# A change to a kernel

A Trainium2 kernel in raw Bass. Each change is traced through the code before it is run; then its result is given, and at the end why.

## The inputs

From the reference program:

~~~python
D_MODEL = 2048
BATCH = 1
SEQ = 256
DEPTH = 1
D_MIX = D_MODEL
D_LRU = D_MIX // 2
D_RWKV = D_MIX - D_LRU
LRU_HEADS = 8
LRU_HEAD_DIM = D_LRU // LRU_HEADS
CONV_WIDTH = 4
LRU_C = 8.0
RWKV_HEAD_DIM = 64
RWKV_HEADS = D_RWKV // RWKV_HEAD_DIM
DECAY_LORA = 64
AAA_LORA = 64
GATE_LORA = 160
RWKV_COLS = 3 * D_RWKV + DECAY_LORA + AAA_LORA + GATE_LORA
IN_COLS = 2 * D_LRU + RWKV_COLS
PEER_HEADS = 8
PEER_NKEYS = 128
PEER_EXPERTS = PEER_NKEYS * PEER_NKEYS
PEER_DQ = 256
PEER_DHALF = PEER_DQ // 2
PEER_TOPK = 16
PEER_BLOCK = 128
NORM_EPS = 1e-6
GN_EPS = 64e-5
kernel_name = "hybrid_rglru_rwkv7_peer"
~~~

The reference program's inputs, by name, type and shape:

~~~text
x: float32 [1, 256, 2048]
norm1_g: float32 [1, 2048]
w_in: float32 [1, 2048, 5408]
conv_w: float32 [1, 4, 1024]
conv_b: float32 [1, 1024]
lru_wa: float32 [1, 8, 128, 128]
lru_ba: float32 [1, 1024]
lru_wi: float32 [1, 8, 128, 128]
lru_bi: float32 [1, 1024]
lru_lambda: float32 [1, 1024]
rwkv_mu: float32 [1, 3360]
rwkv_w0: float32 [1, 1024]
rwkv_w2: float32 [1, 64, 1024]
rwkv_a0: float32 [1, 1024]
rwkv_a2: float32 [1, 64, 1024]
rwkv_g2: float32 [1, 160, 1024]
rwkv_k_k: float32 [1, 1024]
rwkv_k_a: float32 [1, 1024]
rwkv_r_k: float32 [1, 16, 64]
rwkv_lnx_w: float32 [1, 1024]
rwkv_lnx_b: float32 [1, 1024]
w_out: float32 [1, 2048, 2048]
norm2_g: float32 [1, 2048]
peer_wq: float32 [1, 2048, 2048]
peer_keys: float32 [1, 8, 2, 128, 128]
peer_u: float32 [1, 16384, 2048]
peer_v: float32 [1, 16384, 2048]
normf_g: float32 [2048]
~~~

## The kernel

This version passes the check below. Parts that the changes do not touch are left out, as marked.

~~~python
from contextlib import ExitStack
import numpy as np
import concourse.bass as bass
from concourse import mybir
F32 = mybir.dt.float32
F32R = mybir.dt.float32r
U32 = mybir.dt.uint32
BF16 = mybir.dt.bfloat16
ALU = mybir.AluOpType
ACT = mybir.ActivationFunctionType
AX_X = mybir.AxisListType.X
P = 128
SEQ = 256
NT2 = SEQ // P
D = 2048
KC = D // P
PIECE = 1024
D_LRU = 1024
CT = D_LRU // P
LORA_TILES = 3
GROUPS = 4
# ... lines 22 to 25 left out
NR = 5
# ... lines 27 to 38 left out
def w_in_order():
# ... lines 40 to 43 left out
    for g in range(1, GROUPS):
        order += group(g) + lru[3 * (g - 1):3 * g]
    return order + lru[9:]
ORDER = w_in_order()
N_IN = len(ORDER)
N_OUT = KC
N_Q = KC
# ... lines 51 to 53 left out
T_OUT = N_IN
T_Q = T_OUT + N_OUT
T_U = T_Q + N_Q
T_V = T_U + N_U
# ... lines 58 to 73 left out
N_GATHER = 6
V_RAWS, V_HIS = 4, 3
V_FIRST, V_EVERY = 10, 6
# ... lines 77 to 82 stand in the diff
RWKV_JOBS = ["zw", "za", "gate", "ss", "kb", "bsum", "vt", "bt", "kt",
             "m1_0", "m1_1", "m3_0", "m3_1", "m2_0", "m2_1"]
for _lv in range(1, 6):
    RWKV_JOBS += [f"y{_lv}_0", f"y{_lv}_1"]
    for _half in range(2):
        RWKV_JOBS += [f"{_kind}{_lv}_{_half}" for _kind in (("t", "tt") if _lv < 5 else ("tt",))]
RWKV_JOBS += ["r0", "yc0", "st0", "sa0", "r1", "st1", "sa1", "r2", "yc1", "st2", "sa2", "r3", "sa3"]
RWKV_JOBS += ["yt"]
def psum_plan():
# ... lines 92 to 95 left out
    for g in range(GROUPS):
# ... lines 97 to 106 left out
    for c in range(CT):
# ... lines 108 to 110 left out
    for t in range(N_Q):
        names.append(("tile", T_Q + t, (T_Q + t) % 2))
        names.append(("sub", t, 2 + t % 4))
    for t in range(N_U):
        names.append(("tile", T_U + t, t % NR))
# ... lines 116 to 119 left out
    for name, i, bank in names:
# ... lines 121 to 126 left out
    for (name, i), (bank, _) in PLAN.items():
# ... lines 128 to 132 left out
def hybrid_layer_kernel(nc, a, out):
    ctx = ExitStack()
    with ctx:
        sems = {}
        def sem(name):
            if name not in sems:
                sems[name] = ctx.enter_context(nc.semaphore(name))
            return sems[name]
# ... lines 141 to 150 left out
        lo = [at(f"lo{i}", [P, PIECE], F32R, raw_at + 4 * PIECE * i) for i in range(NR)]
        hi = [place(f"hi{i}", [P, PIECE], F32R) for i in range(NR)]
        hT_at = base[0]
        hT = place("hT", [P, 2, KC, SEQ], F32R)
        hT_hi, hT_lo = hT[:, 0], hT[:, 1]
# ... lines 156 to 162 left out
        xpad = at("xpad", [P, SEQ + 3], F32, idx_at + 1024)
        diag = [at(f"diag{i}", [P, P], F32, idx_at + o) for i, o in enumerate((448, 2080))]
        mshift_at = base[0]
        mshift = [place(f"mshift{i}", [P, 1 + SEQ]) for i in range(2)]
# ... lines 167 to 171 left out
        def ar(name, first, shape, dt=F32):
            assert first + int(np.prod(shape[1:])) * (2 if dt == BF16 else 4) // 4 <= ARENA_F, name
            return at(name, shape, dt, ARENA + 4 * first)
# ... lines 175 to 189 left out
        wai = nx("wai", [P, 2, CT, P])
        xc = nx("xc", [P, CT, SEQ])
        gate = nx("gate", [P, CT, SEQ])
        yR_hi = nx("yR_hi", [P, CT, SEQ], F32R)
# ... lines 194 to 199 stand in the diff
        inv_at = f[0]
        iP = nx("iP", [P, 2, SEQ])
        kk = nx("kk", [P, 2, SEQ])
# ... lines 203 to 241 left out
        TK = TOPK_TILE * SEQ
        qT = [ar(f"qT{i}", TK + i * SEQ, [P, SEQ]) for i in range(2)]
# ... lines 244 to 319 left out
        raw_in = [sem(f"raw_in{i}") for i in range(NR)]
        hi_done, lo_done, mm_done = sem("hi_done"), sem("lo_done"), sem("mm_done")
        block = ctx.enter_context(nc.Block())
        def col(name, i=0, n=1):
            first = COLS[name][0] + i
            return cols[:, first:first + n]
# ... lines 326 to 331 left out
        omu, oka, psp = idxT[:, 0, 0:27], idxT[:, 0, 32:40], idxT[:, 0, 40:48]
        sp = [idxT[:, 0, 48 + 8 * i:56 + 8 * i] for i in range(7)]
        def bank(name, i):
            return ps[:, PLAN[name, i][0]]
        def freed(name, i):
            return free[PLAN[name, i][0]]
        def wait_full(eng, name, i):
            b, n = PLAN[name, i]
            if name == "tile":
                eng.wait_ge(mm_done, 2 * i + 2)
            else:
                eng.wait_ge(full[b], FULLS[name, i])
        def wait_free(eng, name, i):
            b, n = PLAN[name, i]
            if n:
                eng.wait_ge(free[b], n)
        def wait_read(eng, name, i):
            b, n = PLAN[name, i]
            eng.wait_ge(free[b], n + 1)
        def wait_raw(eng, n, it=0, step=2 * NR):
            eng.wait_ge(raw_in[n % NR], it * (16 * step // NR) + 16 * (n // NR + 1))
        def wait_slot(eng, n, it=0, step=2 * NR):
            eng.wait_ge(mm_done, it * step + (n - NR + 1))
# ... lines 355 to 357 left out
        def dest(t):
            kind, c = ORDER[t]
            if kind == "lora":
                return lora[:, c]
            return rkv[(c // 2) % 2][:, "rkv".index(kind), c % 2]
        @block.sync
        def _(sync):
            xv = a["x"].rearrange("o (t p) d -> p (o t) d", p=P)
            for t in range(NT2):
                for q in range(2):
                    part = slice(PIECE * q, PIECE * q + PIECE)
                    sync.dma_start(x_sb[:, t, part], xv[:, t, part]).then_inc(sem(f"x_in{t}_{q}"), 16)
# ... lines 370 to 372 left out
            def load(n, src):
                if n >= NR:
                    sync.wait_ge(mm_done, n - NR + 1)
                sync.dma_start(raw[n % NR][:, :], src).then_inc(raw_in[n % NR], 16)
# ... lines 377 to 389 left out
            def load_v(k):
                i, half = k // 2, k % 2
                cols_v = slice(PIECE * half, PIECE * half + N_V_COLS[half])
                sync.wait_ge(mm_done, 2 * T_V + max(k - 2 * V_RAWS + 1, 0))
# ... lines 394 to 413 left out
            sync.wait_ge(mm_done, 2 * T_V - 4)
            for g in range(N_FIRST):
                load_one_i(g)
            sync.wait_ge(mm_done, 2 * T_V)
# ... lines 418 to 444 left out
        def _(pool):
            pool.wait_ge(mm_done, 2)
# ... lines 447 to 451 left out
            pool.wait_ge(mm_done, 6)
# ... lines 453 to 459 left out
            pool.wait_ge(mm_done, 12)
# ... lines 461 to 465 left out
            pool.wait_ge(sem("yR_lo"), GROUPS)
# ... lines 467 to 484 left out
            def cast_rows(c):
                if c < N_CAST:
                    pool.wait_ge(mm_done, 2 * T_V - 4 + c // 2)
# ... lines 488 to 539 left out
        def _(act):
            def mark(ins, name, value):
                ins.then_inc(sem(name), 1)
                act.wait_ge(sem(name), value)
            def hi_piece(n, it=0, step=2 * NR):
# ... lines 545 to 547 left out
                nc.scalar.activation(hi[n % NR][:, :], raw[n % NR][:, :], ACT.Copy).then_inc(hi_done, 1)
            def norm_root(i):
                act.wait_ge(sem("ssq_done"), i)
                nc.scalar.activation(sd, ssq, ACT.Sqrt, scale=1.0 / D, bias=eps_c).then_inc(
# ... lines 552 to 559 left out
            def turned_hi(job, gain):
                for j in range(8):
                    wait_full(act, job, j)
                    for c in range(2):
                        ins = nc.scalar.activation(hT_hi[:, 2 * j + c], bank(job, j)[
                            :, c * SEQ:(c + 1) * SEQ], ACT.Copy, scale=col(gain, 2 * j + c))
# ... lines 566 to 568 left out
            for t in range(NT2):
# ... lines 570 to 574 left out
                nc.scalar.activation(sd[:, t:t + 1], ssq[:, t:t + 1], ACT.Sqrt, scale=1.0 / D,
                                     bias=eps_c).then_inc(sem("row_root"), 1)
            hi_piece(0)
            hi_piece(1)
            act.wait_ge(sem("cols_in"), 16)
# ... lines 580 to 600 stand in the diff
                if t:
                    result(t - 1)
# ... lines 603 to 609 stand in the diff
                        sem("lora_act"), 1)
                if t == 6:
                    act.wait_ge(sem("lam_abs"), 1)
                    nc.scalar.activation(sp[1], sp[0], ACT.Exp, scale=-1.0).then_inc(sem("lam_exp"), 1)
                    act.wait_ge(sem("lam_u"), 1)
                    nc.scalar.activation(sp[3], sp[2], ACT.Ln).then_inc(sem("lam_ln"), 1)
            for g in range(GROUPS):
                marks = list(MARKS[g])
                def m(step):
                    if step in ROOM[g]:
                        tile(marks.pop(0))
# ... lines 621 to 623 left out
                for c in range(2):
                    ins = nc.scalar.activation(
                        w65[:, 4 * c:4 * c + 4, 1:65],
                        bank("zw", g)[:, c * SEQ:(c + 1) * SEQ].rearrange("p (k t) -> p k t", t=CHUNK),
                        ACT.Tanh, scale=0.5, bias=hw0[:, 2 * g + c:2 * g + c + 1])
                ins.then_inc(freed("zw", g), 1)
                wait_full(act, "za", g)
                for c in range(2):
                    ins = nc.scalar.activation(aT[:, c], bank("za", g)[:, c * SEQ:(c + 1) * SEQ],
                                               ACT.Tanh, scale=0.5, bias=ha0[:, 2 * g + c:2 * g + c + 1])
                ins.then_inc(freed("za", g), 1)
                wait_full(act, "gate", g)
                nc.scalar.activation(gT[:, :, :].rearrange("p c t -> p (c t)"), bank("gate", g),
                                     ACT.Copy).then_inc(freed("gate", g), 1)
                act.wait_ge(sem("scan_done"), g + 1)
                nc.scalar.activation(iP[:, :, :].rearrange("p c (k t) -> p (c k) t", t=CHUNK),
                                     P65[:, :, 1:65], ACT.Exp, scale=0.5 * EXPM).then_inc(
                    sem("ip_done"), 1)
                act.wait_ge(sem("ip_done"), g + 1)
                nc.scalar.activation(P65[:, :, :], P65[:, :, :], ACT.Exp, scale=-0.5 * EXPM).then_inc(
# ... lines 644 to 650 left out
                for name, dst in (("vt", Vt), ("bt", Bt), ("kt", Kt)):
                    wait_full(act, name, g)
                    nc.scalar.activation(dst[:, :, :, :].rearrange("p c k t -> p (c k t)"),
                                         bank(name, g), ACT.Copy).then_inc(freed(name, g), 1)
                m(4)
                for lv in range(1, 6):
                    for half in range(2):
                        for name, dst in (("t", Tm), ("tt", TT)):
# ... lines 659 to 662 left out
                            nc.scalar.activation(
                                dst[:, 4 * half:4 * half + 4].rearrange("p a b -> p (a b)"),
                                bank(job, g)[:, 0:4 * CHUNK], ACT.Copy).then_inc(freed(job, g), 1)
                for c in range(4):
                    rows = slice(64 * (c % 2), 64 * (c % 2) + 64)
                    wait_full(act, f"r{c}", g)
                    nc.scalar.activation(Rm[rows, :, :].rearrange("p a b -> p (a b)"),
                                         bank(f"r{c}", g)[rows, 0:256], ACT.Copy).then_inc(
# ... lines 671 to 679 left out
                nc.scalar.activation(yR_hi[:, 2 * g:2 * g + 2, :], yT[:, :, :], ACT.Copy).then_inc(
# ... lines 681 to 686 left out
            act.wait_ge(sem("yR_lo"), GROUPS)
            for c in range(CT):
# ... lines 689 to 691 left out
                nc.scalar.activation(li[:, c], bank("lru", c)[:, SEQ:2 * SEQ], ACT.Tanh, scale=0.5,
                                     bias=hbi[:, c:c + 1]).then_inc(freed("lru", c), 1)
# ... lines 694 to 709 left out
            for h in range(2):
                act.wait_ge(sem("yL_f32"), h + 1)
                nc.scalar.activation(lru_part(yL_hi, h), lru_part(lt, h), ACT.Copy).then_inc(
# ... lines 713 to 716 left out
            for t in range(NT2):
# ... lines 718 to 723 left out
                nc.scalar.activation(sd[:, t:t + 1], ssq[:, t:t + 1], ACT.Sqrt, scale=1.0 / D,
                                     bias=eps_c).then_inc(sem("row_root"), 1)
            turned_hi("x2", "g2")
            def scores_out(t):
                wait_full(act, "sub", t)
                nc.scalar.activation(sub[:, :, t, :], bank("sub", t)[:, 0:2 * P].rearrange(
                    "p (a b) -> p a b", a=2), ACT.Copy).then_inc(freed("sub", t), 1)
            for t in range(N_Q):
                hi_piece(2 * (T_Q + t) + 2)
                hi_piece(2 * (T_Q + t) + 3)
                if t >= 2:
# ... lines 735 to 741 stand in the diff
            def scores_in(i, part=slice(0, SEQ)):
                wait_full(act, "tile", T_U + i)
                nc.scalar.activation(Zq[:, i // 4, part, i % 4], bank("tile", T_U + i)[:, part],
                                     ACT.Copy).then_inc(sem("z_in"), 1)
            for i in range(N_U):
                if i < N_U - 1:
                    hi_piece(2 * (T_U + i) + 2)
                    hi_piece(2 * (T_U + i) + 3)
# ... lines 750 to 763 left out
                if i == U_FIRST:
                    for q in range(3):
                        wait_full(act, "idx", q)
                        nc.scalar.activation(idxT[:, q], bank("idx", q)[:, 0:SEQ], ACT.Copy).then_inc(
                            freed("idx", q), 1)
            def v_hi(k):
# ... lines 770 to 772 left out
                act.wait_ge(mm_done, 2 * T_V + max(k - 2 * V_HIS + 1, 0))
                nc.scalar.activation(vhi[i % V_HIS][:, cols_v], vraw[i % V_RAWS][:, cols_v],
                                     ACT.Copy).then_inc(hi_done, 1)
            def one_hot_jt(g):
                wait_jcast(act, g)
                if g < N_FIRST:
                    act.wait_ge(mm_done, 2 * T_V - 3 + g // 2)
                elif g < N_FIRST + 2:
                    act.wait_ge(mm_done, 2 * T_V)
# ... lines 782 to 788 left out
            def gates_in(g):
                act.wait_ge(sem("gates_made"), g + 1)
                nc.scalar.activation(
                    Zq[:, :, TOK4 * g:TOK4 * g + TOK4, :].rearrange(
                        "p q t k -> p q (t k)").rearrange("p q (k t) -> p q k t", k=4),
                    gate_bank(g).rearrange("p (t q k) -> p q k t", t=TOK4, k=4), ACT.Copy).then_inc(
                    sem("gates_placed"), 1)
            def weights_turned(t):
                act.wait_ge(sem("wT_out"), t + 1)
                nc.scalar.activation(wT[:, t], sum_bank(t)[:, 0:P], ACT.Copy).then_inc(
# ... lines 799 to 803 left out
            wait_read(act, "tile", T_U + N_U - 1)
            scores_in(N_U - 1, LAST_TOKENS[1])
            for s in range(N_TOK4 + S_LAG + 1):
                if s % 2 == 0 and N_FIRST <= s + 1 < N_TOK4:
                    one_hot_jt(s + 1)
                if s % 2 and 3 <= s <= N_TOK4 + 1:
                    b = (s - 3) // 2
                    act.wait_ge(sem("picks_summed"), 2 * b + 2)
                    nc.scalar.activation(wgt[:, 8 * b:8 * b + 8], wgt[:, 8 * b:8 * b + 8],
                                         ACT.Gelu_apprx_tanh).then_inc(sem("gelu_done"), 1)
# ... lines 814 to 821 left out
            def act_hi(q, part=slice(0, 4)):
                if q >= 2:
                    act.wait_ge(mm_done, 2 * T_V + 8 * (q - 1))
                nc.scalar.activation(
                    a_hi[q % 2][:, part, :].rearrange("p k (g t) -> p k g t", t=TOK4),
                    Zq[:, q].rearrange("p t k -> p (t k)").rearrange(
                        "p (g k t) -> p k g t", k=4, t=TOK4)[:, part], ACT.Copy).then_inc(
# ... lines 829 to 864 left out
        def _(dve):
# ... lines 866 to 871 left out
            def mark(ins, name, value):
                ins.then_inc(sem(name), 1)
                dve.wait_ge(sem(name), value)
            def out_of(ins, name, i):
                ins.then_inc(freed(name, i), 1)
                wait_read(dve, name, i)
            def lo_piece(n, it=0, step=2 * NR):
                dve.wait_ge(hi_done, it * step + (n + 1))
                V.tensor_tensor(lo[n % NR][:, :], raw[n % NR][:, :], hi[n % NR][:, :].bitcast(F32),
                                ALU.subtract).then_inc(lo_done, 1)
# ... lines 882 to 884 left out
            def stt(o, i0, s, i1, op0, op1):
                return V.scalar_tensor_tensor(out=o, in0=i0, scalar=s, in1=i1, op0=op0, op1=op1)
# ... lines 887 to 896 left out
            def turned_lo(job, gain):
                for j in range(8):
# ... lines 899 to 903 left out
                    ins.then_inc(freed(job, j), 1)
# ... lines 905 to 929 left out
            ts(omu, colr("mu"), -1.0, 1.0, ALU.mult, ALU.add)
# ... lines 931 to 936 left out
            mark(ins, "identb_done", 1)
            def result(t):
                kind, c = ORDER[t]
                if kind == "xb":
                    wait_read(dve, "tile", t)
                    link(ts(xc[:, c], xpad[:, 3:3 + SEQ], col("conv_w", 3 * CT + c), col("conv_b", c),
                            ALU.mult, ALU.add))
                    link(stt(xc[:, c], xpad[:, 2:2 + SEQ], col("conv_w", 2 * CT + c), xc[:, c],
                             ALU.mult, ALU.add))
                    link(stt(xc[:, c], xpad[:, 1:1 + SEQ], col("conv_w", CT + c), xc[:, c],
                             ALU.mult, ALU.add))
                    mark(stt(xc[:, c], xpad[:, 0:SEQ], col("conv_w", c), xc[:, c],
# ... lines 949 to 958 stand in the diff
                    result(t - 1)
            for t in range(9):
                tile(t)
                if t == 4:
                    dve.wait_ge(sem("lora_act"), 2)
                    mark(ts(lora[:, 1:3], lora[:, 1:3], 0.5, 0.5, ALU.mult, ALU.add), "lora_done", 1)
                if t == 6:
                    link(ts(sp[5], colr("lam"), -1.0, None, ALU.mult))
                    mark(V.tensor_tensor(sp[0], colr("lam"), sp[5], ALU.max), "lam_abs", 1)
                    dve.wait_ge(sem("lam_exp"), 1)
                    mark(ts(sp[2], sp[1], 1.0, None, ALU.add), "lam_u", 1)
# ... lines 970 to 975 left out
                    link(stt(sp[4], sp[5], 0.0, sp[4], ALU.max, ALU.add))
# ... lines 977 to 988 left out
            for g in range(GROUPS):
                marks = list(MARKS[g])
# ... lines 991 to 1010 left out
                mark(V.tensor_copy(sq[:, :, :].rearrange("p c (k i) -> p (c k) i", i=64),
# ... lines 1012 to 1020 left out
                for c in range(2):
                    ins = stt(rk[:, c], R[:, c], cg("r_k", c), k2[:, c], ALU.mult, ALU.mult)
                mark(ins, "rk_done", g + 1)
                m(2)
                wait_full(dve, "kb", g)
                out_of(V.tensor_tensor(kk[:, :, :].rearrange("p c t -> p (c t)"),
# ... lines 1027 to 1029 left out
                mark(V.tensor_tensor(bt[:, :, :], bb[:, :, :], iP[:, :, :], ALU.mult), "bk_done", g + 1)
                dve.wait_ge(sem("p_done"), g + 1)
                link(stt(ARt[:, 0].rearrange("p c (k t) -> p (c k) t", t=CHUNK),
                         kk[:, :, :].rearrange("p c (k t) -> p (c k) t", t=CHUNK), -1.0,
                         P65[:, :, 0:64], ALU.mult, ALU.mult))
                mark(V.tensor_tensor(ARt[:, 1].rearrange("p c (k t) -> p (c k) t", t=CHUNK),
                                     R.rearrange("p c (k t) -> p (c k) t", t=CHUNK),
                                     P65[:, :, 1:65], ALU.mult), "ar_done", g + 1)
                m(3)
# ... lines 1039 to 1044 stand in the diff
                    return V.tensor_tensor(
                        dst, bank(job, g).rearrange("p (n w q) -> p n w q", n=4, w=2),
                        mU.unsqueeze(1).broadcast_to([P, 4, 2, CHUNK]), ALU.mult)
                for par in range(2):
# ... lines 1049 to 1052 left out
                    out_of(masked(f"m1_{par}", L1[:, mine]), f"m1_{par}", g)
                    wait_full(dve, f"m3_{par}", g)
                    out_of(V.tensor_tensor(
                        Tm[:, mine, :], bank(f"m3_{par}", g)[:, 0:4 * CHUNK].rearrange(
                            "p (n q) -> p n q", n=4), mask_b(m0, 4), ALU.mult), f"m3_{par}", g)
                    V.tensor_tensor(Tm[:, mine, :], Tm[:, mine, :], mask_b(idc[:, :], 4), ALU.add)
                    mark(V.tensor_tensor(TT[:, mine, :], TT[:, mine, :], mask_b(idc[:, :], 4), ALU.add),
                         "first_inverse", 2 * g + par + 1)
# ... lines 1061 to 1067 stand in the diff
                        wait_full(dve, job, g)
                        out_of(V.tensor_tensor(Ym[:, 4 * half:4 * half + 4],
                                               bank(job, g)[:, 0:4 * CHUNK].rearrange(
                                                   "p (a q) -> p a q", a=4),
                                               mask_b(masks[:, 3 + lv], 4), ALU.mult), job, g)
                    if lv < 3:
                        lo_piece(2 * mid + 1 + lv)
                    if lv == 3:
                        result(mid - 1)
                for c in range(4):
# ... lines 1078 to 1084 left out
                    out_of(V.tensor_copy(SA[rows, c // 2].rearrange("p a b -> p (a b)"),
                                         bank(f"sa{c}", g)[rows, 0:256]), f"sa{c}", g)
                    if c < 3:
                        wait_full(dve, f"st{c}", g)
                        out_of(V.tensor_tensor(ST[(c + 1) % 2][:, :, :],
# ... lines 1090 to 1092 left out
                    if c % 2:
# ... lines 1094 to 1097 left out
                        link(V.tensor_reduce(gsum[:, t], yp, AX_X, ALU.add))
                        out_of(stt(yd, gsum[:, t].unsqueeze(2).broadcast_to([P, 4, 64]), -1.0 / 64, yp,
                                   ALU.mult, ALU.add), f"yc{t}", g)
                        link(V.tensor_tensor(ysq[:, :, :], yd, yd, ALU.mult))
                        mark(V.tensor_reduce(gvar[:, t], ysq[:, :, :], AX_X, ALU.add),
                             "gvar_done", 2 * g + t + 1)
                    m(6 + c)
                    if c == 2:
# ... lines 1106 to 1111 stand in the diff
                             cg("lnb", c), ALU.mult, ALU.add)
                out_of(ins, "yt", g)
                link(V.tensor_tensor(yT[:, :, :], yT[:, :, :], bon[:, :, :], ALU.add))
                mark(V.tensor_tensor(yT[:, :, :], yT[:, :, :], gT[:, :, :], ALU.mult), "y_f32", g + 1)
                dve.wait_ge(sem("yR_hi"), g + 1)
                mark(V.tensor_tensor(yR_lo[:, 2 * g:2 * g + 2, :], yT[:, :, :],
                                     yR_hi[:, 2 * g:2 * g + 2, :].bitcast(F32), ALU.subtract),
                     "yR_lo", g + 1)
            result(N_IN - 1)
# ... lines 1121 to 1124 left out
            for h in range(2):
                wait_read(dve, "lru", LRU_HALF[h][-1])
                link(stt(lru_part(li, h), lru_part(li, h), 1.0, lru_part(xc, h), ALU.add, ALU.mult))
            lo_out(4, 5)
            for h in range(2):
                dve.wait_ge(sem("la_lt_done"), h + 1)
                link(V.tensor_tensor(lru_part(lr, h), lru_part(la, h), lru_part(la, h), ALU.mult))
# ... lines 1132 to 1139 stand in the diff
                lo_out(8 + 2 * h, 8 + 2 * h)
                for c in LRU_HALF[h]:
                    link(V.tensor_tensor_scan(lr[:, c], la[:, c], li[:, c], 0.0, ALU.mult, ALU.add))
                    if c == LRU_HALF[h][1]:
                        lo_out(9 + 2 * h, 9 + 2 * h)
                mark(V.tensor_tensor(lru_part(lt, h), lru_part(lr, h), lru_part(gate, h), ALU.mult),
# ... lines 1146 to 1153 left out
            def add_rows(t, chunks):
                dve.wait_ge(mm_done, 2 * T_Q) if t else dve.wait_ge(sem("rows_out"), 1)
                for j in chunks:
                    xs = x2[:, t, j * 512:(j + 1) * 512]
                    V.tensor_tensor(xs, xs, bank("out", 4 * t + j), ALU.add).then_inc(
                        freed("out", 4 * t + j), 1)
            def norm_rows(t):
                dve.wait_ge(sem("squares_done"), 4 * t + 4)
                V.tensor_reduce(ssq[:, t:t + 1], ssq8[:, 4 * t:4 * t + 4], AX_X, ALU.add).then_inc(
# ... lines 1163 to 1167 left out
            add_rows(0, range(4))
            norm_rows(0)
            add_rows(1, range(4))
# ... lines 1171 to 1177 stand in the diff
            def u_lo(n):
                lo_piece(n)
# ... lines 1180 to 1187 stand in the diff
                        lambda: (link(V.match_replace(tmp, vals[:, 0:8], src, NEG)),
                                 link(V.max(vals[:, 8:16], tmp)),
                                 link(V.max_index(idx[:, 8:16], vals[:, 8:16], tmp)))]
# ... lines 1191 to 1208 left out
            for i in range(4):
                wait_read(dve, "sub", N_Q - 4 + i)
            steps = [step for t in range(NT2) for h in range(HEADS) for step in head_steps(h, t)]
            piece = 2 * T_U + 2
            while steps:
                u_lo(piece)
                for _ in range(1 + piece % 2):
                    if steps:
                        steps.pop(0)()
# ... lines 1218 to 1295 left out
            def v_lo(k):
# ... lines 1297 to 1299 left out
                V.tensor_tensor(vlo[i % V_RAWS][:, cols_v], vraw[i % V_RAWS][:, cols_v],
                                vhi[i % V_HIS][:, cols_v].bitcast(F32), ALU.subtract).then_inc(lo_done, 1)
            def one_hot_jt(g):
                wait_jcast(dve, g)
                if g < N_FIRST:
                    dve.wait_ge(mm_done, 2 * T_V - 3 + g // 2)
                elif g < N_FIRST + 2:
                    dve.wait_ge(mm_done, 2 * T_V)
# ... lines 1308 to 1311 left out
            def chosen(g):
                dve.wait_ge(sem("picks_out"), g + 1)
                wait_one_i(dve, g)
                pb = pick_bank(g).rearrange("p (t i) -> p t i", t=TOK4)
                V.tensor_tensor(pb, pb, one_i(g)[:, :, :], ALU.mult).then_inc(
# ... lines 1317 to 1375 left out
            def add_dense(t, j):
                dve.wait_ge(mm_done, 2 * (T_V + N_V) - 1 + t)
# ... lines 1378 to 1380 left out
            def row_sum(t):
                dve.wait_ge(sem("squares_done"), 8 + (5 if t == 0 else 8))
                V.tensor_reduce(ssq[:, t:t + 1], ssq8[:, 4 * t:4 * t + 4], AX_X, ALU.add).then_inc(
# ... lines 1384 to 1387 left out
            def scaled_out(t, xs, part):
                stt(xs, xs, rs[:, t:t + 1], gf[:, part], ALU.mult, ALU.mult).then_inc(
# ... lines 1390 to 1411 left out
        def _(pe):
            def mm(o, lhsT, rhs, start, stop):
                return nc.tensor.matmul(o, lhsT, rhs, start=start, stop=stop, skip_group_check=True)
            def project(n, o, turning=None):
                half = n % 2
                for k in range(8):
                    kc = 8 * half + k
# ... lines 1419 to 1427 stand in the diff
                if half == 0 and first == 0:
# ... lines 1429 to 1441 stand in the diff
                if 0 in pieces:
# ... lines 1443 to 1461 stand in the diff
                    for w, lhsT, s, e in ((hi[n % NR], ah, start, False), (lo[n % NR], ah, False, False),
                                          (hi[n % NR], al, False, stop)):
                        for j in range(2):
                            ins = mm(banks(t, j), lhsT, w[:, j * 512:(j + 1) * 512], s, e)
                ins.then_inc(mm_done, 1)
            def turn(i, job, rows):
                pe.wait_ge(sem("diag_done"), 2 * i + 2)
                for j in range(8):
                    wait_free(pe, job, j)
                    for c in range(2):
                        for t in range(NT2):
                            kc = 2 * j + c
                            ins = mm(bank(job, j)[:, c * SEQ + t * P:c * SEQ + (t + 1) * P],
                                     rows[:, t, kc * P:(kc + 1) * P], diag[t][:, :],
                                     c == 0 and t == 0, c == 1 and t == 1)
                    ins.then_inc(full[PLAN[job, j][0]], 1)
            for t in range(NT2):
                pe.wait_ge(sem("diag_done"), t + 1)
                for j in range(8):
                    if t == 0:
                        wait_free(pe, "x1", j)
                    for c in range(2):
                        kc = 2 * j + c
                        ins = mm(bank("x1", j)[:, c * SEQ + t * P:c * SEQ + (t + 1) * P],
                                 x_sb[:, t, kc * P:(kc + 1) * P], diag[t][:, :],
# ... lines 1487 to 1489 left out
            for t in range(9):
                tile(t, turning=None if t else "x1")
# ... lines 1492 to 1495 left out
            for g in range(GROUPS):
                marks = list(MARKS[g])
# ... lines 1498 to 1512 left out
                for c in range(2):
                    izw = mm(ozw[:, c * SEQ:(c + 1) * SEQ], wa2[0:64, chans(c)], lora[0:64, 0],
                             c == 0, c == 1)
                    iza = mm(oza[:, c * SEQ:(c + 1) * SEQ], wa2[64:128, chans(c)], lora[64:128, 0],
# ... lines 1517 to 1519 left out
                o = job("gate")
                for c in range(2):
                    for k in range(2):
                        ins = mm(o[:, c * SEQ:(c + 1) * SEQ], g2[:, k, chans(c)], lora[:, 1 + k],
                                 c == 0 and k == 0, c == 1 and k == 1)
                done(ins, "gate")
# ... lines 1526 to 1528 left out
                for c in range(2):
                    for t in range(NT2):
                        q = 2 * c + t
                        ins = mm(o[:, 2 * q:2 * q + 2], sq[:, c, t * P:(t + 1) * P], blk[:, 0:P:64],
# ... lines 1533 to 1537 left out
                for q in range(4):
                    ins = mm(o[:, q * P:(q + 1) * P],
                             sq[:, q // 2, (q % 2) * P:(q % 2 + 1) * P], ident[:, :], q == 0, q == 3)
                done(ins, "kb")
                m(3)
# ... lines 1543 to 1548 stand in the diff
                        pe.wait_ge(sem("bk_done"), g + 1)
                    for c in range(2):
                        for t in range(NT2):
# ... lines 1552 to 1558 left out
                def scores(kind, width, lhs, rhs):
                    outs = [job(f"{kind}_{par}") for par in range(2)]
                    for c in range(2):
                        for t in range(NT2):
                            for q in range(2):
# ... lines 1564 to 1567 left out
                                for par in range(2):
# ... lines 1569 to 1571 left out
                                    ins.append(mm(o, lhs(half_rows(par), c, tok),
                                                  rhs(half_rows(par), c, tok), first, last))
                    for par in range(2):
                        done(ins[par], f"{kind}_{par}")
# ... lines 1576 to 1578 left out
                mid = marks.pop(0)
                tile_part(mid, 0, 0, 8)
# ... lines 1581 to 1587 left out
                for lv in range(1, 6):
                    for half in range(2):
# ... lines 1590 to 1592 left out
                        if lv > 1:
                            wait_read(pe, f"t{lv - 1}_{half}", g)
# ... lines 1595 to 1603 left out
                    for half in range(2):
                        wait_read(pe, f"y{lv}_{half}", g)
                        if lv > 1:
                            wait_read(pe, f"tt{lv - 1}_{half}", g)
# ... lines 1608 to 1682 left out
            pe.wait_ge(sem("conv_done"), CT)
# ... lines 1684 to 1689 left out
            def out_piece(c, half):
# ... lines 1691 to 1698 left out
                else:
                    pe.wait_ge(sem("yL_lo"), 1 if c < CT + CT // 2 else 2)
                pe.wait_ge(lo_done, n + 1)
# ... lines 1702 to 1713 left out
            pe.wait_ge(lo_done, n_last + 2)
            for t in range(NT2):
# ... lines 1716 to 1723 left out
                ins.then_inc(mm_done, 2) if t else ins.then_inc(sem("rows_out"), 1)
            for t in range(NT2):
                pe.wait_ge(sem("diag_done"), NT2 + t + 1)
                for j in range(8):
                    if t == 0:
                        wait_free(pe, "x2", j)
                    for c in range(2):
                        kc = 2 * j + c
                        ins = mm(bank("x2", j)[:, c * SEQ + t * P:c * SEQ + (t + 1) * P],
                                 x2[:, t, kc * P:(kc + 1) * P], diag[t][:, :],
# ... lines 1734 to 1736 left out
            def key_scores(t):
                wait_free(pe, "sub", t)
                pe.wait_ge(sem("keys_in"), 16)
                wait_read(pe, "tile", T_Q + t)
                for tt in range(NT2):
                    ins = mm(bank("sub", t)[:, tt * P:(tt + 1) * P], qT[t % 2][:, tt * P:(tt + 1) * P],
                             keysT[:, t], tt == 0, tt == 1)
                ins.then_inc(full[PLAN["sub", t][0]], 1)
            for t in range(N_Q):
                tile(T_Q + t, turning=None if t else "x2")
                if t:
                    key_scores(t - 1)
            key_scores(N_Q - 1)
            for i in range(N_U):
                if i == U_FIRST:
                    pe.wait_ge(sem("sel_done"), 1)
                    for q in range(3):
                        wait_free(pe, "idx", q)
                        for t in range(NT2):
# ... lines 1756 to 1762 stand in the diff
                    pe.wait_ge(sem("picks_summed"), g - 2)
                for k in range(TOK4):
                    ins = mm(pick_bank(g)[:, k * P:(k + 1) * P], one_jt(g)[:, k],
                             Zq[:, :, TOK4 * g + k, :], k == 0, k == TOK4 - 1)
                ins.then_inc(sem("picks_out"), 1)
            def gates(g):
# ... lines 1769 to 1772 left out
                for k in range(TOK4):
                    ins = mm(gate_bank(g)[:, k * P:(k + 1) * P], oneJ[g % N_ONEJ][:, k],
# ... lines 1775 to 1781 left out
            for i in range(N_U - NR, N_U):
                wait_read(pe, "tile", T_U + i)
            for s in range(N_TOK4 + S_LAG):
                if TOK4 * s == LAST_TOKENS[1].start:
                    b, n = PLAN["tile", T_U + N_U - 1]
# ... lines 1787 to 1804 left out
            for i in range(N_V - 1):
                pe.wait_ge(sem("alo_done"), i + 1 if i < 4 else 4 + i // 4)
                for half in range(2):
                    pe.wait_ge(lo_done, 2 * (T_V + i) + half + 1)
                    for t in range(NT2):
                        ins = dense(i, t, range(2 * half, 2 + half))
                    ins.then_inc(mm_done, 1)
            pe.wait_ge(lo_done, 2 * (T_V + N_V))
            for t in range(NT2):
                dense(N_V - 1, t, range(3)).then_inc(mm_done, 1)
# ... lines 1815 to 1837 left out
def kernel(**inputs):
# ... lines 1839 to 1845 left out
    for t, (kind, c) in enumerate(ORDER):
# ... lines 1847 to 1866 left out
    for name, arr in arrays.items():
        arr = np.ascontiguousarray(arr)
        fed[f"in_{name}"] = arr
        aps[name] = nc.dram_tensor(f"in_{name}", arr.shape, _mybir.dt.from_np(arr.dtype),
                                   kind="ExternalInput").ap()
# ... lines 1872 to 1875 left out
~~~

## The check

Each version is built for the chip and then run in the instruction-level simulator with its race detector on. The run must end, and the outputs must be finite and agree with the reference within bounds. A version can fail by a data race, a semaphore race, a deadlock, NaN or inf, wrong values, a read of memory that it has not written, or a refusal by the build. The simulator fills memory that was never written with NaN and refuses most reads of bytes that still belong to an earlier tile.

## Change 1, to the kernel above

~~~diff
--- before.py
+++ after.py
@@ -77,6 +77,7 @@
 N_ONEJ, N_ONEI, N_ONEG = 4, 10, 4
 N_FIRST, N_CAST = 4, 4
 PICKS = HEADS * TOPK
+RESULTS = [sum(kind != "xb" for kind, _ in ORDER[:t]) for t in range(N_IN + 1)]
 SHIFTED = [t for t, (kind, _) in enumerate(ORDER) if kind in ("lora", "r", "k", "v")]
 MU = {t: {"r": 0, "k": CT, "v": 2 * CT, "lora": 3 * CT}[ORDER[t][0]] + ORDER[t][1] for t in SHIFTED}
 MARKS = [range(9, 18), range(18, 27), range(27, 36), range(36, N_IN)]
@@ -194,6 +195,7 @@
         yR_lo = nx("yR_lo", [P, CT, SEQ], F32R)
         rkv = [nx(f"rkv{i}", [P, 3, 2, SEQ]) for i in range(2)]
         lora = nx("lora", [P, 3, SEQ])
+        zt = [ar(f"zt{i}", 31000 + SEQ * i, [P, SEQ]) for i in range(2)]
         group_at = f[0]
         w65 = nx("w65", [P, 8, 65])
         aT = nx("aT", [P, 2, SEQ])
@@ -580,21 +582,17 @@
             turned_hi("x1", "g1")
             def result(t):
                 kind, c = ORDER[t]
-                wait_full(act, "tile", t)
-                pb = bank("tile", t)[:, 0:SEQ]
-                if kind == "xb":
-                    if c:
-                        act.wait_ge(sem("conv_done"), c)
-                    nc.scalar.activation(xpad[:, 3:3 + SEQ], pb, ACT.Copy).then_inc(freed("tile", t), 1)
-                elif kind == "gate":
-                    nc.scalar.activation(gate[:, c], pb, ACT.Gelu_apprx_tanh).then_inc(
-                        freed("tile", t), 1)
-                else:
+                if kind == "gate":
+                    wait_read(act, "tile", t)
+                    nc.scalar.activation(gate[:, c], zt[t % 2][:, :], ACT.Gelu_apprx_tanh).then_inc(
+                        sem("result_in"), 1)
+                elif kind != "xb":
                     q = SHIFTED.index(t)
+                    wait_read(act, "tile", t)
                     if q >= 2:
-                        wait_read(act, "tile", SHIFTED[q - 2])
-                    nc.scalar.activation(mshift[q % 2][:, 1:1 + SEQ], pb, ACT.Copy,
-                                         scale=col("mu", MU[t])).then_inc(sem("mu_done"), 1)
+                        act.wait_ge(sem("shifted_done"), q - 1)
+                    nc.scalar.activation(mshift[q % 2][:, 1:1 + SEQ], zt[t % 2][:, :], ACT.Copy,
+                                         scale=col("mu", MU[t])).then_inc(sem("result_in"), 1)
             def tile(t):
                 hi_piece(2 * t + 2)
                 hi_piece(2 * t + 3)
@@ -603,7 +601,7 @@
             for t in range(9):
                 tile(t)
                 if t == 3:
-                    wait_read(act, "tile", 2)
+                    act.wait_ge(sem("shifted_done"), 3)
                     nc.scalar.activation(lora[0:64, 0], lora[0:64, 0], ACT.Tanh).then_inc(
                         sem("lora_act"), 1)
                     nc.scalar.activation(lora[:, 1:3], lora[:, 1:3], ACT.Tanh, scale=0.5).then_inc(
@@ -735,7 +733,7 @@
                     scores_out(t - 2)
                 wait_full(act, "tile", T_Q + t)
                 nc.scalar.activation(qT[t % 2][:, :], bank("tile", T_Q + t)[:, 0:SEQ], ACT.Copy).then_inc(
-                    freed("tile", T_Q + t), 1)
+                    sem("z_in"), 1)
             scores_out(N_Q - 2)
             scores_out(N_Q - 1)
             act.wait_ge(sem("x2_out"), 16)
@@ -949,10 +947,19 @@
                              ALU.mult, ALU.add), "conv_done", c + 1)
                 elif kind != "gate":
                     q = SHIFTED.index(t)
-                    dve.wait_ge(sem("mu_done"), q + 1)
-                    out_of(stt(dest(t), bank("tile", t)[:, 0:SEQ], omu[:, MU[t]:MU[t] + 1],
-                               mshift[q % 2][:, 0:SEQ], ALU.mult, ALU.add), "tile", t)
+                    dve.wait_ge(sem("result_in"), RESULTS[t + 1])
+                    mark(stt(dest(t), zt[t % 2][:, :], omu[:, MU[t]:MU[t] + 1],
+                             mshift[q % 2][:, 0:SEQ], ALU.mult, ALU.add), "shifted_done", q + 1)
+            def add_halves(t):
+                wait_full(dve, "tile", t)
+                if RESULTS[max(t - 1, 0)]:
+                    dve.wait_ge(sem("result_in"), RESULTS[t - 1])
+                z = xpad[:, 3:3 + SEQ] if ORDER[t][0] == "xb" else zt[t % 2][:, :]
+                V.tensor_reduce(z, bank("tile", t).rearrange("p (a t) -> p t a", a=2), AX_X,
+                                ALU.add).then_inc(freed("tile", t), 1)
             def tile(t):
+                if t:
+                    add_halves(t - 1)
                 lo_piece(2 * t + 2)
                 lo_piece(2 * t + 3)
                 if t:
@@ -1039,6 +1046,8 @@
                 wait_full(dve, "bsum", g)
                 out_of(V.tensor_tensor(bon[:, :, :].rearrange("p c t -> p (c t)"), bank("bsum", g),
                                        Vv.rearrange("p c t -> p (c t)"), ALU.mult), "bsum", g)
+                mid = marks.pop(0)
+                add_halves(mid - 1)
                 def mask_b(mask, n):
                     return mask.unsqueeze(1).broadcast_to([P, n, CHUNK])
                 def masked(job, dst):
@@ -1061,7 +1070,6 @@
                 for par in range(2):
                     wait_full(dve, f"m2_{par}", g)
                     out_of(masked(f"m2_{par}", L2[:, 4 * par:4 * par + 4]), f"m2_{par}", g)
-                mid = marks.pop(0)
                 for lv in range(1, 6):
                     for half in range(2):
                         job = f"y{lv}_{half}"
@@ -1106,6 +1114,8 @@
                         unit_rows(g, 0)
                 unit_rows(g, 1)
                 dve.sem_inc(sem("y_rows_done"), 1)
+                if g == GROUPS - 1:
+                    add_halves(N_IN - 1)
                 wait_full(dve, "yt", g)
                 for c in range(2):
                     ins = ts(yT[:, c], bank("yt", g)[:, c * SEQ:(c + 1) * SEQ], cg("lnw", c),
@@ -1132,8 +1142,7 @@
                 mark(stt(lru_part(lt, h), lru_part(lr, h), 1.0, lru_part(lt, h), ALU.add, ALU.mult),
                      "om_done", h + 1)
                 lo_out(6 + h, 6 + h)
-            for c in range(CT):
-                wait_read(dve, "tile", ORDER.index(("gate", c)))
+            dve.wait_ge(sem("result_in"), RESULTS[N_IN])
             for h in range(2):
                 dve.wait_ge(sem("om_root"), h + 1)
                 link(stt(lru_part(li, h), lru_part(li, h), 0.5, lru_part(lt, h), ALU.mult, ALU.mult))
@@ -1171,7 +1180,7 @@
             norm_rows(1)
             turned_lo("x2", "g2")
             def z_add(i, part=slice(0, SEQ), n=0):
-                dve.wait_ge(sem("z_in"), i + n + 1)
+                dve.wait_ge(sem("z_in"), N_Q + i + n + 1)
                 lo_part = slice(SEQ + part.start, SEQ + part.stop)
                 V.tensor_tensor(Zq[:, i // 4, part, i % 4], bank("tile", T_U + i)[:, lo_part],
                                 Zq[:, i // 4, part, i % 4], ALU.add).then_inc(freed("tile", T_U + i), 1)
@@ -1180,8 +1189,16 @@
                 i = n // 2 - T_U - 3
                 if n % 2 and i >= 0:
                     z_add(i)
+            def q_add(t):
+                dve.wait_ge(sem("z_in"), t + 1)
+                V.tensor_tensor(qT[t % 2][:, :], bank("tile", T_Q + t)[:, SEQ:2 * SEQ], qT[t % 2][:, :],
+                                ALU.add).then_inc(freed("tile", T_Q + t), 1)
             for n in range(2 * T_Q + 2, 2 * T_U + 2):
                 lo_piece(n)
+                if n % 2 and n // 2 - T_Q >= 2:
+                    q_add(n // 2 - T_Q - 2)
+            q_add(N_Q - 2)
+            q_add(N_Q - 1)
             def top16(vals, idx, src, tmp):
                 return [lambda: (link(V.max(vals[:, 0:8], src)),
                                  link(V.max_index(idx[:, 0:8], vals[:, 0:8], src))),
@@ -1419,9 +1436,9 @@
                     if turning and kc % 2 == 0:
                         wait_read(pe, turning, kc // 2)
                     wh, wl = (w[n % NR][:, k * P:(k + 1) * P] for w in (hi, lo))
-                    mm(o, wh, hT_hi[:, kc], half == 0 and k == 0, False)
-                    mm(o, wh, hT_lo[:, kc], False, False)
-                    ins = mm(o, wl, hT_hi[:, kc], False, half == 1 and k == 7)
+                    mm(o.rearrange("p (a t) -> p a t", a=2), wh, hT[:, :, kc], half == 0 and k == 0,
+                       False)
+                    ins = mm(o[:, 0:SEQ], wl, hT_hi[:, kc], False, half == 1 and k == 7)
                 ins.then_inc(mm_done, 1)
             def tile_part(t, half, first, last):
                 n = 2 * t + half
@@ -1429,13 +1446,12 @@
                     wait_free(pe, "tile", t)
                 if first == 0:
                     pe.wait_ge(lo_done, n + 1)
-                o = bank("tile", t)[:, 0:SEQ]
+                o = bank("tile", t)
                 for k in range(first, last):
                     kc = 8 * half + k
                     wh, wl = (w[n % NR][:, k * P:(k + 1) * P] for w in (hi, lo))
-                    mm(o, wh, hT_hi[:, kc], kc == 0, False)
-                    mm(o, wh, hT_lo[:, kc], False, False)
-                    ins = mm(o, wl, hT_hi[:, kc], False, kc == 15)
+                    mm(o.rearrange("p (a t) -> p a t", a=2), wh, hT[:, :, kc], kc == 0, False)
+                    ins = mm(o[:, 0:SEQ], wl, hT_hi[:, kc], False, kc == 15)
                 if last == 8:
                     ins.then_inc(mm_done, 1)
             def tile(t, turning=None, pieces=(0, 1)):
@@ -1443,19 +1459,7 @@
                     wait_free(pe, "tile", t)
                 for n in (2 * t + q for q in pieces):
                     pe.wait_ge(lo_done, n + 1)
-                    project(n, bank("tile", t)[:, 0:SEQ], turning)
-            def wide_tile(t):
-                wait_free(pe, "tile", t)
-                for half in range(2):
-                    n = 2 * t + half
-                    pe.wait_ge(lo_done, n + 1)
-                    for k in range(8):
-                        kc = 8 * half + k
-                        wh, wl = (w[n % NR][:, k * P:(k + 1) * P] for w in (hi, lo))
-                        mm(bank("tile", t).rearrange("p (a t) -> p a t", a=2), wh, hT[:, :, kc],
-                           kc == 0, False)
-                        ins = mm(bank("tile", t)[:, 0:SEQ], wl, hT_hi[:, kc], False, kc == KC - 1)
-                    ins.then_inc(mm_done, 1)
+                    project(n, bank("tile", t), turning)
             def rows_out(n, act_hi, act_lo, banks, start, stop):
                 for t in range(NT2):
                     ah, al = (x[:, t * P:(t + 1) * P] for x in (act_hi, act_lo))
@@ -1543,6 +1547,7 @@
                 o = job("bsum")
                 pe.wait_ge(sem("rk_done"), g + 1)
                 done(mm(o, blk, rk[:, :, :].rearrange("p c t -> p (c t)"), True, True), "bsum")
+                pe.wait_ge(sem("shifted_done"), LORA_TILES + 6 * (g + 1))
                 for name, src in (("vt", vv), ("bt", bt), ("kt", kt)):
                     o = job(name)
                     if name == "bt":
@@ -1756,7 +1761,7 @@
                             ins = nc.tensor.transpose(bank("idx", q)[:, t * P:(t + 1) * P], sel[:, t, q],
                                                       ident[:, :])
                         ins.then_inc(full[PLAN["idx", q][0]], 1)
-                wide_tile(T_U + i)
+                tile(T_U + i)
             def picks(g):
                 pe.wait_ge(sem(f"oneJT_made{g % 2}"), g // 2 + 1)
                 if g >= 3:
~~~

### Trace

1. Hunks in order.
- `RESULTS[t]` counts non-xb tiles before t.
- `zt` is two [P, SEQ] buffers at arena word 31000.
- ACT `result` reads `zt`, increments `result_in`, drops the xb copy and waits on `shifted_done`. The t == 3 wait becomes `shifted_done` >= 3.
- ACT q copies increment `z_in` instead of freeing the bank.
- DVE gains `add_halves`, and `result` marks `shifted_done`.
- `mid` is popped earlier. There is a last `add_halves(N_IN - 1)`, and a wait on `RESULTS[N_IN]`.
- `z_add` waits are shifted by N_Q.
- `q_add` adds the second half-bank into `qT` and frees the bank.
- PE `project`, `tile_part` and `tile` use whole banks and `wide_tile` is removed. A `shifted_done` wait comes before "vt".

2. Counts. ORDER has 9 + 27 + 7 = 43 tiles, so N_IN = 43. With 8 xb tiles, RESULTS[43] = 35. There are 3 + 24 = 27 shifted tiles. N_OUT = N_Q = 16, so T_OUT = 43, T_Q = 59, T_U = 75.

3. Are the operands legal? The moving operand `hT[:, :, kc]` is 2 x 256 = 512 columns, and the output is 512 fp32, one 2 KiB bank. The start matmul covers all 512 columns, so the later `o[:, 0:SEQ]` adds and does not overwrite. `tensor_reduce` takes one PSUM input and writes SBUF. The space after word 31512 cannot be formed because ARENA_F is left out. `ar` asserts it at the build.

4. Could `zt` be overwritten early? `add_halves(0)` skips the wait since RESULTS[0] = 0. `add_halves(2)` waits for `result_in` >= RESULTS[1] = 1, ACT's read of tile 0. DVE's own read of tile 0 ended at `shifted_done` = 1. For tile 20 the wait covers tiles 0 to 18. The last, 42, covers up to 40. The first read of `zt` by ACT follows `wait_read(act, "tile", t)`, which the reduce's increment meets. This closes.

5. `xpad` is now written and read on DVE. `wait_read(dve, "tile", t)` orders the reduce before the conv, and the earlier conv ended with a wait on `conv_done`. No gap shows.

6. `mshift`: for q = 2 ACT waits for `shifted_done` >= 1, the read of q = 0. For q = 26 it waits for 25. DVE waits for `result_in` >= RESULTS[t + 1] before its read. Both directions are ordered.

7. Deadlock in the first section? DVE `tile(t)` begins with `add_halves(t - 1)`, which needs PE tile t - 1. That needs lo pieces up to 2t - 1, made in DVE `tile(t - 2)`. It needs ACT results up to t - 3, whose banks were reduced by then. At t = 3 ACT waits for DVE `result(2)`, in DVE `tile(3)`, which needs only ACT's result 2. No cycle there.

8. The groups: `mid` is popped after m(3), and no m() call is printed between the old and new place. `add_halves(mid)` follows in the next `tile`. PE's `LORA_TILES + 6 * (g + 1)` is 9 at g = 0, reached by `result(8)`, which DVE needs for its own `Vv` at "bsum". At g = 3 it is 27, the total. The ACT positions of some m() calls are left out and are not guessed.

9. `z_in`: ACT gives 16 increments for q, then one for each U part. `z_add(i)` waits for 16 + i + 1 (plus n), so it matches.

10. `q_add` by hand. The loop is `range(2 * T_Q + 2, 2 * T_U + 2)` = 120 to 151. The condition is `n % 2 and n // 2 - T_Q >= 2`.
- n = 121: 60 - 59 = 1, none.
- n = 123: 61 - 59 = 2, `q_add(0)`.
- n = 137: 68 - 59 = 9, `q_add(7)`.
- n = 149: 74 - 59 = 15, `q_add(13)`.
- n = 151: 75 - 59 = 16, `q_add(14)`.

After the loop come `q_add(N_Q - 2)` = `q_add(14)` and `q_add(15)`. Is tile 14 added twice? n = 151 is inside the range and odd, so yes: the calls are 0 to 14, then 14, then 15.

11. What orders the second `q_add(14)`? Its only wait is `z_in` >= 15, already met by the first. It reads and writes `qT[0]`, which the first call wrote immediately before, with no wait on the first's completion. The Trainium skill's VectorE page states that the drain between ops does not make a same-engine read-after-write safe and that a semaphore is needed. The first call's increment of `freed` is never waited for by DVE.

12. PE side: `key_scores(14)` waits with `wait_read(pe, "tile", T_Q + 14)`, met by the first `q_add(14)`. It then reads `qT[0]` in fp32 matmuls. The second call writes the same 256 columns meanwhile. Nothing makes DVE wait for PE or PE wait for the second add.

13. The bank count: tile 73 is in bank 73 % 2 = 1. Two increments of `free[1]` come from one tile. The U tile with t % NR = 1 is also in bank 1, and later waits on `free[1]` pass one increment early. Values would also be off: `qT[0]` may hold wh·lo twice, a small correction term.

14. Earlier q trips have no such fault. For t >= 2 ACT overwrites `qT[t % 2]` only after `scores_out(t - 2)`, which follows `key_scores(t - 2)`, and that follows its `q_add`. The PE wait for bank reuse, tile T_Q + 2, needs `q_add(0)`, which comes right after piece 123, the last piece that tile needs.

15. Ranking. The input section closes in the printed lines. The duplicate `q_add(14)` is met on every schedule. Its two unwaited accesses to `qT[0]` on DVE come first, then the conflict with PE's read, and the surplus bank increments follow. The forecast is a data race on `qT[0]`, met before any output comparison.

Verdict before the run: it fails with a data race (chance of passing: 5 in 100).

### Result

The version failed with a data race.

~~~text
RaceCondition: Single-core race (core 0)
READ(qT0_138) without proper synchronization with prior op WRITE(qT0_138) which is DVE instruction #669, but this READ is only synchronized with DVE instructions through #663.
Prior Instruction I-8301 : DVE TensorTensor wait:S[z_in]>=15 out=[dt.float32@qT0_138_set:[[256, 128], [1, 256]]] in=[dt.float32@ps_set+768:[[4096, 128], [1, 256]], dt.float32@qT0_138_set:[[256, 128], [1, 256]]] op=AluOpType.add  update:S[bank_free1]++1
Current Instruction I-8303 : DVE TensorTensor wait:S[z_in]>=15 out=[dt.float32@qT0_138_set:[[256, 128], [1, 256]]] in=[dt.float32@ps_set+768:[[4096, 128], [1, 256]], dt.float32@qT0_138_set:[[256, 128], [1, 256]]] op=AluOpType.add  update:S[bank_free1]++1
~~~

## Trying a fix

Steps 10 and 11 found it: I-8301 is the `q_add(14)` of n = 151, I-8303 the repeat after the loop. Both carry `z_in` >= 15 and `bank_free1`++, and the second reads `qT0_138` unordered. The repair must leave one add per tile, so the repeat goes.

~~~diff
--- before.py
+++ after.py
@@ -1198,5 +1198,4 @@
                 if n % 2 and n // 2 - T_Q >= 2:
                     q_add(n // 2 - T_Q - 2)
-            q_add(N_Q - 2)
             q_add(N_Q - 1)
             def top16(vals, idx, src, tmp):
~~~

The loop gives `q_add` 0 to 14 and the tail gives 15, so each of the 16 tiles is added once and frees its bank once. ACT's `z_in` orders each add behind its copy, and `key_scores` waits for the add. `z_add` still counts from N_Q, as ACT does. The remaining risk is a fault in the later sections, which the race may have hidden; their waits in print agree, so a pass is likely. Chance of passing: 88 in 100.

The patched version passed the check.

The pass confirms that the duplicate add was the only fault the check found in this version. The patched version was not run on a chip. The patch cures the fault: it adds no wait and gives up neither an overlap nor any part of the change, since each of the 16 q tiles still gets its add. The printed code shows no other doubled finishing call.

## Why change 1 failed

The deciding rule is the one that step 11 takes from the Trainium skill's VectorE page: the drain does not make a same-engine read-after-write safe, and a semaphore does. Step 11 puts it a little too strictly: that page also reports that one intervening op on the engine removed the stale read, but no op stands between the two calls here. Before the change, ACT alone wrote each `qT` buffer, in one copy per tile, so DVE had no in-place update there to repeat.

By the code a chip would be harmed too: the second half could be added twice, and a later wait on the bank could pass early. How large the output error would be was not run.

The trace in hindsight. The forecast was right. Step 10 decided it by running the loop to n = 151, and step 11 named the very access that the message reports. Step 8 leans on left-out `m()` positions and says so. The pass of the patched version settles, for the checker, the doubts over `zt`, `mshift`, the earlier `mid` and the group waits. The further faults of steps 12 and 13, the write against PE's read and the surplus `free[1]` increment, come from the same extra call, and the patched version has neither.

To carry over. When a lagged call is added inside a loop with calls after it to finish the rest, compute the index at the loop's last trip and check that each item is handled exactly once. Where VectorE must update the same bytes in place twice in a row, the second update has to be ordered behind the first, for example by a wait. Where the second is a mistake, as here, a wait would order it and still leave the value added twice.
